# A change to a kernel

A Trainium2 kernel in raw Bass. Each change is traced through the code before it is run; then its result is given, and at the end why.

## The inputs

From the reference program:

~~~python
D_MODEL = 1024
BATCH = 1
SEQ = 256
DEPTH = 2
CHUNK = 64
Q_BLOCK = 128
EPS = 1e-6
A_HEADS = 4
A_DK = 64
A_DV = 2 * A_DK
B_HEADS = 4
B_DH = 64
IDX_HEADS = 8
IDX_DIM = 32
DSA_TOPK_MAX = 256
C_HEADS = 4
C_Q_LORA = 256
C_KV_LORA = 128
C_NOPE = 32
C_ROPE = 16
C_DV = 64
ROPE_THETA = 10000.0
REL_BUCKETS = 32
REL_MAX_DIST = 128
N_GROUPS = 4
EXPERTS_PER_GROUP = 8
N_EXPERTS = N_GROUPS * EXPERTS_PER_GROUP
TOP_K_IN_GROUP = 2
D_EXPERT = 512
MOE_BLOCK = 256
IN_SPLITS = (A_HEADS * 2 * A_DK, A_HEADS * 2 * A_DK, A_HEADS * A_DV,
             B_HEADS * B_DH, B_HEADS * B_DH, B_HEADS * B_DH,
             IDX_HEADS * IDX_DIM, IDX_DIM, IDX_HEADS,
             C_Q_LORA, C_KV_LORA, C_ROPE)
D_IN = sum(IN_SPLITS)
D_MIX = A_HEADS * A_DV + B_HEADS * B_DH + C_HEADS * C_DV
kernel_name = "hymba_style_diff_dsa_mla_hiermoe"
_drawn_inputs = setup_inputs
def setup_inputs(seed: int = 0) -> dict:
    key = jax.random.key(seed)
    ks = jax.random.split(key, 24)
    f32 = jnp.float32
    def nrm(k, shape, scale):
        return jax.random.normal(k, shape, f32) * scale
    def gain(k, shape):
        return 1.0 + 0.02 * jax.random.normal(k, shape, f32)
    return {
        "x": nrm(ks[0], (BATCH, SEQ, D_MODEL), 1.0),
        "w_in": nrm(ks[1], (DEPTH, D_MODEL, D_IN), D_MODEL ** -0.5),
        "w_out": nrm(ks[2], (DEPTH, D_MIX, D_MODEL), D_MIX ** -0.5),
        "norm_mix": gain(ks[3], (DEPTH, D_MODEL)),
        "norm_ffn": gain(ks[4], (DEPTH, D_MODEL)),
        "rel_bias": nrm(ks[5], (REL_BUCKETS, A_HEADS + B_HEADS), 0.5),
        "lam_q1": nrm(ks[6], (DEPTH, A_DK), 0.1),
        "lam_k1": nrm(ks[7], (DEPTH, A_DK), 0.1),
        "lam_q2": nrm(ks[8], (DEPTH, A_DK), 0.1),
        "lam_k2": nrm(ks[9], (DEPTH, A_DK), 0.1),
        "diff_subln": gain(ks[10], (DEPTH, A_DV)),
        "mla_q_norm": gain(ks[11], (DEPTH, C_Q_LORA)),
        "mla_kv_norm": gain(ks[12], (DEPTH, C_KV_LORA)),
        "w_uq": nrm(ks[13], (DEPTH, C_Q_LORA, C_HEADS * (C_NOPE + C_ROPE)), C_Q_LORA ** -0.5),
        "w_ukv": nrm(ks[14], (DEPTH, C_KV_LORA, C_HEADS * (C_NOPE + C_DV)), C_KV_LORA ** -0.5),
        "w_group": nrm(ks[15], (DEPTH, D_MODEL, N_GROUPS), D_MODEL ** -0.5),
        "b_group": nrm(ks[16], (DEPTH, N_GROUPS), 0.01),
        "w_expert": nrm(ks[17], (DEPTH, D_MODEL, N_EXPERTS), D_MODEL ** -0.5),
        "b_expert": nrm(ks[18], (DEPTH, N_EXPERTS), 0.01),
        "w_gate": nrm(ks[19], (DEPTH, N_EXPERTS, D_MODEL, D_EXPERT), D_MODEL ** -0.5),
        "w_up": nrm(ks[20], (DEPTH, N_EXPERTS, D_MODEL, D_EXPERT), D_MODEL ** -0.5),
        "w_down": nrm(ks[21], (DEPTH, N_EXPERTS, D_EXPERT, D_MODEL), D_EXPERT ** -0.5),
        "norm_final": gain(ks[22], (D_MODEL,)),
    }
def setup_inputs(seed=0):
    import zlib
    import numpy as np
    out = dict(_drawn_inputs(seed))
    spreads = {}
    factors = {'mla_q_norm': 4.51,
     'mla_kv_norm': 3.78,
     'b_group': 4.081,
     'b_expert': 3.679,
     'norm_final': 8.009,
     'lam_q2': 4.663}
    for name, (base, spread) in spreads.items():
        noise = np.random.default_rng([zlib.crc32(name.encode()), seed]).standard_normal(out[name].shape)
        drawn = base * np.exp(spread * noise) if base else spread * noise
        out[name] = __import__('jax').numpy.asarray(drawn.astype(out[name].dtype))
    for name, factor in factors.items():
        out[name] = (out[name] * factor).astype(out[name].dtype)
    return out
~~~

## The kernel

This version passes the check below. Parts that the changes do not touch are left out, as marked.

~~~python
import math
from contextlib import ExitStack
import numpy as np
import concourse.bass as bass
from concourse import mybir
ALU = mybir.AluOpType
ACT = mybir.ActivationFunctionType
AX = mybir.AxisListType
F32 = mybir.dt.float32
BF16 = mybir.dt.bfloat16
U32 = mybir.dt.uint32
I32 = mybir.dt.int32
P = 128
D_MODEL, SEQ, DEPTH, CHUNK = 1024, 256, 2, 64
EPS = 1e-6
A_HEADS, A_DK = 4, 64
# ... lines 17 to 23 left out
N_GROUPS, PER_GROUP, D_EXPERT = 4, 8, 512
N_EXPERTS = N_GROUPS * PER_GROUP
R_EXP = 8
R_COLS = R_EXP + N_EXPERTS
TOK = SEQ // P
KD = D_MODEL // P
KE = D_EXPERT // P
SLOTS, ALL_SLOTS = 8, 11
SLOT = KD * 512
CAP = 32
QUAD = P // CAP
HALF = D_EXPERT // 2
BODY = 8
ROUNDS = N_EXPERTS // BODY
EXTRA = (8, 9, 10)
# ... lines 39 to 60 left out
RMS = 7
# ... lines 62 to 86 left out
    half = REL_BUCKETS // 2
# ... lines 88 to 101 left out
def freed_in_order():
    order = []
    for m in range(ROUNDS):
        last, at_end = m == ROUNDS - 1, (m + 1) * BODY - 1
# ... lines 106 to 139 left out
def at(layer, per_layer, n):
    return layer * per_layer + n
class Own:
    def __init__(self, eng, sem):
        self.eng, self.sem, self.n = eng, sem, 0
        eng.sem_clear(sem)
    def mark(self, ins):
        ins.then_inc(self.sem, 1)
        self.n += 1
        return self.n
    def after(self, n=None):
        self.eng.wait_ge(self.sem, self.n if n is None else n)
    def link(self, ins):
        self.mark(ins)
        self.after()
# ... lines 155 to 158 left out
def trunk(nc, x_d, w_in, w_out, norm_mix, norm_ffn, rel_bias, lam_q1, lam_k1, lam_q2, lam_k2,
# ... lines 160 to 162 left out
    bias_d = nc.dram_tensor("bias_rows", (P, 8 * SEQ), F32, kind="Internal")
    ctx = ExitStack()
    with ctx:
        def sb(name, n, dt=F32):
            return ctx.enter_context(nc.sbuf_tensor(name, [P, n], dt))[:, :]
        def sem(name):
            return ctx.enter_context(nc.semaphore(name))
# ... lines 170 to 176 stand in the diff
        pgt_ps = pv[:, 1, 2 * P:(2 + TOK) * P]
        ring = sb("ring", SLOTS * SLOT).rearrange("p (s n) -> p s n", s=SLOTS)
        x = sb("x", TOK * D_MODEL).rearrange("p (t f) -> p t f", t=TOK)
        rows = sb("rows", TOK * D_MODEL).rearrange("p (t f) -> p t f", t=TOK)
        xT = sb("xT", KD * SEQ).rearrange("p (j s) -> p j s", j=KD)
        lam_in = sb("lam_in", 4 * A_DK).rearrange("p (v d) -> p v d", v=4)
        lam_product = sb("lam_product", A_DK)
        gain_T = sb("gain_T", DEPTH * KD).rearrange("p (l j) -> p l j", l=DEPTH)
        bias = sb("bias", 9 * SEQ).rearrange("p (h k) -> p h k", h=9)
# ... lines 186 to 190 left out
        gain_end = lowrank[:, 0:D_MODEL]
# ... lines 192 to 204 left out
        zeros = sb("zeros", P + 512, BF16)
# ... lines 206 to 213 left out
        def take(n):
            taken[0] += n
            assert taken[0] <= arena.shape[1]
            return arena[:, taken[0] - n:taken[0]]
# ... lines 218 to 233 left out
        score = (take(P), take(2 * P))
        ik4 = logit[:, 1, 0:TOK * P].rearrange("p (t n) -> p t n", t=TOK)
        diag = logit[:, 0, 0:TOK * P].rearrange("p (t s) -> p t s", t=TOK)
        gain_ffn = zT_flat[:, 2048:2048 + D_MODEL]
        weighted = zT_flat[:, 0:D_MODEL]
        junk = rows[:, 1, 0:512]
        extra = (arena[:, ARENA - SLOT:], arena[:, ARENA - 2 * SLOT:ARENA - SLOT],
                 (x.rearrange("p t f -> p (t f)"), bias[:, 0:8, :].rearrange("p h k -> p (h k)")))
        taken[0] = 0
# ... lines 243 to 249 stand in the diff
        pgate = take(TOK * P).rearrange("p (t e s) -> p t e s", t=TOK, e=QUAD)
        pgT = take(2 * TOK * P).rearrange("p (b t s) -> p b t s", b=2, t=TOK)
        hid = take(2 * P).rearrange("p (b c h s) -> p b c h s", b=2, c=HALF // P, h=2)
        e_neg = take(P).rearrange("p (c n) -> p c n", c=HALF // P)
        one0 = take(N_EXPERTS)
        cnt = take(N_EXPERTS)
        flags = take(N_EXPERTS * MORE)
        codes = take(OVER)
        assert taken[0] <= 2048 + D_MODEL
# ... lines 259 to 287 left out
        bias_out, bias_back, x_weighted, sums_open, rows_ready = sem("bias_out"), sem("bias_back"), sem("x_weighted"), sem("sums_open"), sem("rows_ready")
        sums_zeroed, upper_spent, upper_in = sem("sums_zeroed"), sem("upper_spent"), sem("upper_in")
# ... lines 290 to 296 left out
        gain_in, small_in, final_in = sem("gain_in"), sem("small_in"), sem("final_in")
        end_weighted, hn_upper_ready = sem("end_weighted"), sem("hn_upper_ready")
        router_in = sem("router_in")
        ssq_ready, rms_ready, pads_ready = sem("ssq_ready"), sem("rms_ready"), sem("pads_ready")
# ... lines 301 to 303 left out
        lg_done, lg_read, pv_done, pv_read = sem("lg_done"), sem("lg_read"), sem("pv_done"), sem("pv_read")
# ... lines 305 to 311 stand in the diff
        chosen0_ready, picked0 = sem("chosen0_ready"), sem("picked0")
        chosen_ready, pos_done, over_ready = sem("chosen_ready"), sem("pos_done"), sem("over_ready")
        pick_ready, pgate_ready, pgt_read = sem("pick_ready"), sem("pgate_ready"), sem("pgt_read")
        wide_done, wide_read = sem("wide_done"), sem("wide_read")
        gu_done, gu_read, h_done, neg_exped, hid_ready = (
            sem("gu_done"), sem("gu_read"), sem("h_done"), sem("neg_exped"), sem("hid_ready"))
        acc_done = sem("acc_done")
        o_pick, o_pgt_read, o_wide, o_wide_read, o_gu, o_gu_read, o_h, o_neg, o_hid, o_comb = (
            sem(f"over_{n}") for n in ("pick", "pgt_read", "wide", "wide_read", "gu", "gu_read", "h",
                                       "neg", "hid", "comb"))
        own_dve, own_over, own_pool = sem("own_dve"), sem("own_over"), sem("own_pool")
# ... lines 323 to 348 left out
        def load_small(eng, l):
# ... lines 350 to 361 left out
            for dst, src in loads:
                eng.dma_start(dst, src).then_inc(small_in, 16)
        def load_router(eng, l):
# ... lines 365 to 371 left out
            for dst, src in loads:
                eng.dma_start(dst, src).then_inc(router_in, 16)
        block = ctx.enter_context(nc.Block())
        @block.sync
        def _(sp):
# ... lines 377 to 383 left out
            for l in range(DEPTH):
# ... lines 385 to 407 left out
                for m in range(ROUNDS):
# ... lines 409 to 426 left out
                    for c in order_of(m):
                        e, part = chunks_of(m)[c]
# ... lines 429 to 432 left out
                        if m == 0 and c == 5:
                            sp.wait_ge(lg_done, at(l, NS, 8))
                            sp.dma_start(gain_ffn, bcast_row(norm_ffn, l, D_MODEL)).then_inc(gain_f_in, 16)
                            if l == DEPTH - 1:
                                sp.dma_start(gain_end, bass.AP(norm_final.tensor, norm_final.offset, [[0, P], [1, D_MODEL]])
                                             ).then_inc(final_in, 16)
                        i, fill = HOME[m * 3 * BODY + c]
                        s = slot_of(l, i)
                        if m == 0 and c == REFILL[0]:
                            pieces = [(n % 3, l * N_EXPERTS + n // 3, slot_of(l, HOME[n][0])) for n in REFILL]
                            for a, b in ((0, 2), (2, 4), (4, KD)):
                                if b < KD:
                                    sp.wait_ge(steps_used, at(l, 2, b // 2))
                                else:
                                    sp.wait_ge(gu_done, at(l, ROUNDS * BODY, 1))
# ... lines 448 to 452 left out
                        if m == 0 and c == BEHIND_OUT:
                            sp.wait_ge(upper_spent, l + 1)
                            sp.dma_start(chunk(s, 512)[:, KD // 2:], (gate_v, up_v)[part][e][:, KD // 2:]).then_inc(upper_in, 16)
                        sp.wait_ge(slot_free[s], at(l, FILLS[s], fill))
                        if m == 0 and c in EXTRA[0:2]:
                            sp.wait_ge(ssq_ready, l * RMS + 5)
                        if m == 0 and c == EXTRA[2]:
                            sp.wait_ge(sums_open, l + 1)
# ... lines 461 to 472 left out
                        if m == 0 and c == EXTRA[1]:
                            if l < 1:
                                sp.wait_ge(bias_out, 16)
                            e, part = chunks_of(m)[EXTRA[2]]
                            w = (gate_v, up_v, down_v)[part][l * N_EXPERTS + e]
                            sp.dma_start(pieces_of(ALL_SLOTS - 1, part)[1], w[:, KD // 2:]).then_inc(slot_full[ALL_SLOTS - 1], 16)
# ... lines 479 to 487 left out
            for t in range(TOK):
                sp.wait_ge(hn_ready, t + 1)
                sp.wait_ge(hn_upper_ready, t + 1)
                sp.dma_start(out_tiled[t], rows[:, t, :]).then_inc(out_done, 16)
            sp.wait_ge(out_done, 16 * TOK)
        @block.gpsimd
        def _(pool):
# ... lines 495 to 504 left out
            def rms_of(own, base, n, a, b, add_eps=False):
                pool.wait_ge(ssq_ready, base + n)
# ... lines 507 to 514 left out
            for l in range(DEPTH):
# ... lines 516 to 521 left out
                own.after()
                pool.sem_inc(pads_ready, 1)
                rms_of(own, base, 3, 2, 6)
                if l < 1:
                    pool.wait_ge(bias_in, 16)
                    nc.gpsimd.memset(bias[0:64, 0:8, SEQ - CHUNK:], NEG).then_inc(bias_ready, 1)
                rms_of(own, base, 4, 6, 10)
                rms_of(own, base, 5, 10, 14)
                rms_of(own, base, 6, 14, 15)
# ... lines 531 to 537 stand in the diff
                nc.gpsimd.tensor_tensor(rms[:, t:t + 1], mean[:, t:t + 1], con[:, C_HALF:C_HALF + 1], ALU.pow
                                        ).then_inc(rms_ready, 1)
        @block.scalar
        def _(act):
            def copy(out, in_, **k):
                return nc.scalar.activation(out, in_, ACT.Copy, **k)
            def square_sums(l):
                for t in range(TOK):
                    if l == 0:
# ... lines 547 to 552 stand in the diff
            act.dma_start(gain_T, norm_mix.rearrange("l (p j) -> p l j", j=KD)).then_inc(gain_in, 16)
            act.dma_start(onehot, onehot_d).then_inc(tables_in, 16)
            act.dma_start(table, rel_bias).then_inc(tables_in, 16)
            act.dma_start(gain_R, ffn_blocks_d.rearrange("p (l j) -> p l j", l=DEPTH)).then_inc(gain_r_in, 16)
            def store_lines():
                act.wait_ge(line_done, 1)
                copy(lines, pv[:, 0, 0:LINE]).then_inc(line_copied, 1)
                act.wait_ge(line_copied, 1)
                act.dma_start(bass.AP(lines_d, 0, [[8 * LINE, P], [LINE, 8], [1, LINE]]), spread(lines, 1, 8)).then_inc(lines_out, 16)
            def load_bias():
                act.wait_ge(lines_out, 16)
                act.dma_start(bias[:, 0:8, :], bass.AP(lines_d, P - 1, [[LINE - 1, P], [P * LINE, 8], [1, SEQ]])).then_inc(bias_in, 16)
            for l in range(DEPTH):
# ... lines 566 to 576 left out
                def pair(i, frees=None):
                    copy(zT[:, i:i + 2, :], pj_wait(frees).rearrange("p (i s) -> p i s", i=2)).then_inc(pj_read, 1)
# ... lines 579 to 594 left out
                def turned(s):
# ... lines 596 to 600 left out
                    copy(pT[:, s % 2, 0:n], src[:, 0:n]).then_inc(tr_read, 1)
                def mixT(t):
# ... lines 603 to 608 left out
                    copy(xT[:, 0:4, t * P:(t + 1) * P], src.rearrange("p (j s) -> p j s", j=4), scale=gsub).then_inc(read, 1)
                square_sums(l)
                if l == 0:
                    act.wait_ge(tables_in, 32)
                    copy(table_wide.rearrange("b (h c) -> b h c", h=8), spread(table, 2, P // 8)).then_inc(table_spread, 1)
                for t in range(TOK):
                    src = pj_wait(0 if t == TOK - 1 else None)[:, 0:R5]
                    act.wait_ge(rms_ready, l * RMS + t + 1)
# ... lines 617 to 620 left out
                    copy(r5[:, t, :], src, scale=rms[:, t:t + 1]).then_inc(pj_read, 1)
# ... lines 622 to 631 left out
                copy(zT[:, 14, :], pj_wait()[:, 0:SEQ]).then_inc(pj_read, 1)
                dots_out(0); dots_out(1)
                copy(bv, pj_wait(1).rearrange("p (t n) -> p t n", t=TOK)).then_inc(pj_read, 1)
# ... lines 635 to 639 left out
                for t in range(TOK):
                    copy(cT[:, :, t * P:(t + 1) * P], tr_wait()[:, 0:3 * P].rearrange("p (k s) -> p k s", k=3)
# ... lines 642 to 646 left out
                for dst in (qcT, kcT):
                    copy(dst, tr_wait().rearrange("p (g s) -> p g s", g=2)).then_inc(tr_read, 1)
                map_pair(0); exp(0); exp(1)
                map_pair(4); turned(0); turned(1); exp(2); exp(3)
                copy(av[:, 0, :], pj_wait()).then_inc(pj_read, 1)
# ... lines 652 to 654 left out
                copy(av[:, 1, :], pj_wait(5)).then_inc(pj_read, 1)
                turned(10); turned(11); exp(12); exp(13); turned(12); turned(13)
                mixT(0)
                exp(14); exp(15); turned(14); turned(15)
# ... lines 659 to 667 stand in the diff
                for t in range(TOK):
                    here = slice(t * P, (t + 1) * P)
                    if t == 0:
                        router_in_T(1, xT[:, 0:4, here], tr[:, 0])
# ... lines 672 to 678 stand in the diff
                    act.wait_ge(x_weighted, at(l, TOK, t + 1))
                    act.wait_ge(rms_ready, l * RMS + 6 + t)
                    for half in range(2):
                        p = slice(64 * half, 64 * half + 64)
                        copy(rows[:, t, :].rearrange("q (j p) -> q p j", j=KD)[:, p, :],
                             weighted[:, 512 * half:512 * half + 512].rearrange("q (p j) -> q p j", j=KD),
# ... lines 685 to 691 stand in the diff
                    act.wait_ge(emax_ready, at(l, TOK, t + 1))
                    nc.scalar.activation(ge[:, t:t + 1], shifted[:, t:t + 1], ACT.Exp).then_inc(eexped, 1)
                def neg_exp(b):
                    return nc.scalar.activation(e_neg, h_ps[:, :, 0:2, :].rearrange("p c h s -> p c (h s)"),
# ... lines 696 to 710 stand in the diff
                    def products_out(e):
                        act.wait_ge(gu_done, at(r, BODY, e + 1))
                        consumed(e, 0)
                        consumed(e, 1)
                        copy(h_rows, gu_ps).then_inc(gu_read, 1)
                    def exponent(e):
# ... lines 717 to 723 stand in the diff
                        done = act.value_load(over_n_i[0:1, 0:1], min_val=0, max_val=MOST_OVER * DEPTH)
                        more = act.value_load(over_n_i[0:1, 1:2], min_val=0, max_val=MOST_OVER)
                        with act.If(more > 0):
                            with act.Fori(0, more) as k:
                                i = done + k
                                act.wait_ge(o_wide, i * 2 + 1)
                                copy(xg[:, :, 0:CAP], wide_ps[:, 0:KD * CAP].rearrange("p (j s) -> p j s", j=KD)
                                     ).then_inc(o_wide_read, 1)
                                act.wait_ge(o_gu, i + 1)
                                copy(h_rows, gu_ps).then_inc(o_gu_read, 1)
# ... lines 734 to 740 stand in the diff
                    for e in range(1, BODY - 1):
                        if m == ROUNDS - 1 and e == BODY - 2:
# ... lines 743 to 748 left out
                        if e == QUAD - 1:
                            gathered(1)
                    if m < ROUNDS - 1:
                        y_out(BODY - 2)
                    products_out(BODY - 1)
                    exponent(BODY - 1)
# ... lines 755 to 769 stand in the diff
            v = nc.vector
            own = Own(dve, own_dve)
            own.mark(v.memset(over_n_f, 0.0))
            own.after()
            dve.wait_ge(consts_in, 16)
            for l in range(DEPTH):
                own = Own(dve, own_dve)
                rbase = l * RMS
# ... lines 778 to 800 left out
                dve.sem_inc(ssq_ready, 1)
# ... lines 802 to 913 left out
                def finish(s):
# ... lines 915 to 917 left out
                    dst = rows[:, t, P * i:P * i + P]
# ... lines 919 to 931 left out
                def mix_norm(t):
                    dve.wait_ge(rms_ready, rbase + (4 + t))
                    dst = rows[:, t, 0:512].rearrange("p (h d) -> p h d", h=A_HEADS)
# ... lines 935 to 956 left out
                def part(t, half):
                    return x[:, t, 512 * half:512 * half + 512]
# ... lines 959 to 1029 left out
                squares(1, 0, 512).then_inc(ssq_ready, 1)
# ... lines 1031 to 1051 left out
                def hidden(b, ready, turned):
# ... lines 1053 to 1058 left out
                    v.tensor_copy(pgT[:, b].rearrange("p t s -> p (t s)"), pgt_ps).then_inc(turned, 1)
                for m in range(ROUNDS):
# ... lines 1061 to 1073 left out
                    if m == ROUNDS - 1:
# ... lines 1075 to 1078 left out
                        with dve.If(more > 0):
                            with dve.Fori(0, more) as k:
# ... lines 1081 to 1093 left out
                                dve.wait_ge(o_comb, i + 1)
# ... lines 1095 to 1118 left out
                    for e in range(BODY):
                        dve.wait_ge(neg_exped, at(r, BODY, e + 1))
                        hidden(e % 2, hid_ready, pgt_read)
                        if e == QUAD - 3:
                            select(1)
                        if e == QUAD - 1:
# ... lines 1125 to 1150 stand in the diff
            mm, turn_ = nc.tensor.matmul, nc.tensor.transpose
            pe.sem_inc(over_free, 1)
            pe.wait_ge(zero_ready, 1)
            for l in range(DEPTH):
# ... lines 1155 to 1167 left out
                def turn_x(t, half):
                    bank = tr_bank() if t == 0 else lg[:, half]
# ... lines 1170 to 1187 left out
                def pair(i, c):
                    bank = pj_bank()
                    columns(bank[:, 0:SEQ], weights(i)[:, :, c:c + P])
                    columns(bank[:, SEQ:2 * SEQ], weights(i)[:, :, c + P:c + 2 * P]).then_inc(pj_done, 1)
# ... lines 1192 to 1208 left out
                def turn_p(s):
                    kind, i, t = STEPS[s]
                    pe.wait_ge(mixed_p, at(l, NS, s + 1))
                    bank = tr_bank()
# ... lines 1213 to 1215 left out
                def values_pair(s):
# ... lines 1217 to 1220 left out
                    bank = pv[:, use_of(s) % 2]
# ... lines 1222 to 1230 left out
                def values(s):
# ... lines 1232 to 1234 left out
                    bank = pv[:, use_of(s) % 2]
                    for k in range(t + 1):
                        ins = mm(bank[:, 0:P], pT[:, s % 2, k * P:(k + 1) * P], av[:, k, i * P:(i + 1) * P],
                                 start=(k == 0), stop=(k == t))
                    ins.then_inc(pv_done, 1)
                for _ in range(8 if l == 0 else 4):
                    mm(tr[:, 0], zeros[:, 0:P], zeros[:, P:P + 512], start=True, stop=True)
                if l == 0:
                    pe.wait_ge(consts_in, 16)
                def turn_in(t):
                    if l == 0:
# ... lines 1246 to 1251 stand in the diff
                        ins.then_inc(xt_done, 1)
# ... lines 1253 to 1256 left out
                if l == 0:
                    for _ in range(3):
                        mm(lg[:, 0], zeros[:, 0:P], zeros[:, P:P + 512], start=True, stop=True)
                for t in range(TOK):
                    bank = pj_bank()
# ... lines 1262 to 1279 left out
                if l == 0:
                    pe.wait_ge(tables_in, 32)
                    pe.wait_ge(table_spread, 1)
                    mm(pv[:, 0, 0:LINE], table_wide, onehot, start=True, stop=True).then_inc(line_done, 1)
                pe.wait_ge(xs_ready, at(l, TOK, TOK))
                def turn_keys():
                    bank = pj_bank()
# ... lines 1287 to 1312 left out
                for t in range(TOK):
                    pe.wait_ge(cn_ready, at(l, 2, t + 1))
                    bank = tr_bank()
# ... lines 1316 to 1318 left out
                columns(bq_bank[:, SEQ:2 * SEQ], weights(2)[:, :, P:2 * P]).then_inc(pj_done, 1)
# ... lines 1320 to 1328 left out
                mm(pv[:, 1, 0:384], cT[:, 2, 0:P], wukv, start=True, stop=True).then_inc(pv_done, 1)
                index_dots(6)
                pe.wait_ge(pv_read, at(l, PV_USES, 1))
                mm(pv[:, 0, 0:384], cT[:, 2, P:2 * P], wukv, start=True, stop=True).then_inc(pv_done, 1)
                pair(2, BK - BQ)
                pe.wait_ge(qk_ready, l + 1)
                for pad in (qpad, kpad):
                    bank = tr_bank()
# ... lines 1337 to 1349 left out
                bank = pj_bank()
# ... lines 1351 to 1359 left out
                columns(map_bank[:, SEQ:2 * SEQ], weights(4)[:, :, 3 * P:4 * P]).then_inc(pj_done, 1)
# ... lines 1361 to 1374 left out
                def turn_mix(t):
                    pe.wait_ge(mix_ready, at(l, 2, t + 1))
# ... lines 1377 to 1379 left out
                def out_upper(t, half):
                    arrived(6 + half)
                    if t == 1:
                        pe.wait_ge(x_added, at(l, PARTS, 2 - half))
# ... lines 1384 to 1388 left out
                def out_lower(t, half):
# ... lines 1390 to 1396 left out
                    ins.then_inc(wo_done, 1)
                def turn_xn(t, half):
                    pe.wait_ge(x_added, at(l, PARTS, 2 + t))
# ... lines 1400 to 1405 left out
                def out_last(upper):
                    if upper:
                        pe.wait_ge(x_added, at(l, PARTS, 2))
                    for i, bank in enumerate((pj[:, 0, 0:SEQ], tr[:, 0, 0:SEQ])):
# ... lines 1410 to 1415 left out
                        if not upper:
                            ins.then_inc(wo_done, 1)
                            if i == 0:
                                router(1, 1, True)
                def turn_last(i):
                    pe.wait_ge(x_added, at(l, PARTS, 4 + i))
# ... lines 1422 to 1448 left out
                def gather_first(t, j0, j1):
                    for j in range(j0, j1):
# ... lines 1451 to 1458 stand in the diff
                turn_xn(0, 0)
# ... lines 1460 to 1465 left out
                mm(pv[:, 0, 64:96], tri, chosen[:, 0, :], start=True, stop=True)
                mm(pv[:, 0, 96:128], ones, chosen[:, 0, :], start=False, stop=False, skip_group_check=True
                   ).then_inc(pos_done, 1)
# ... lines 1469 to 1488 stand in the diff
                mm(pv[:, 1, 64:96], ones, chosen[:, 0, :], start=True, stop=False)
                mm(pv[:, 1, 64:96], ones, chosen[:, 1, :], start=False, stop=True).then_inc(cnt_done, 1)
                def gather(n):
                    last = []
                    for j in range(KD):
                        for t in range(TOK):
                            ins = mm(wide_ps[:, j * n:(j + 1) * n], rows[:, t, j * P:(j + 1) * P], pick[:, t, 0:n],
# ... lines 1496 to 1499 left out
                def gate_up(gate, up, c, other_half=0, signal=False):
                    for j in range(KD):
                        if j == KD // 2 and other_half:
                            pe.wait_ge(wide_read, other_half)
                        for i in range(4):
                            w = (gate, up)[i // 2][j].rearrange("p (d c) -> p d c", c=KE)[:, :, KE // 2 * (i % 2):KE // 2 * (i % 2) + KE // 2]
                            ins = mm(gu_ps[i * CAP:(i + 1) * CAP, :], xg[:, j, c:c + CAP], w,
                                     start=(j == 0), stop=(j == KD - 1), tile_position=(0, i * CAP),
                                     skip_group_check=True)
# ... lines 1509 to 1511 left out
                def turns(i):
# ... lines 1513 to 1515 left out
                    for t in range(TOK):
                        for k in range(KE):
# ... lines 1518 to 1535 stand in the diff
                    def landed(c):
# ... lines 1537 to 1541 left out
                        elif n == SPLIT:
# ... lines 1543 to 1551 left out
                    def tokens(q):
# ... lines 1553 to 1555 left out
                        if q == 1:
                            pe.wait_ge(wide_read, at(r, WIDE, gather_use(1) - 1))
                        if m == 0 and q == 0:
                            for half in range(2):
                                gather_first(TOK - 1, 4 * half, 4 * half + 4).then_inc(wide_done, 1)
                        else:
                            for ins in gather(P):
                                ins.then_inc(wide_done, 1)
                    def spot(e, part):
                        return chunks_of(m).index((e, part))
                    def products(e):
                        q, i, c = e // QUAD, e % QUAD, spot(e, 0)
                        if i == 0:
                            pe.wait_ge(wide_read, at(r, WIDE, gather_use(q)))
                        gate_up(landed(c), landed(c + 1), i * CAP,
                                at(r, WIDE, gather_use(q) + 1) if i == 0 else 0, m == 0 and e == 0).then_inc(gu_done, 1)
# ... lines 1572 to 1579 left out
                    def down_of(e):
                        c = spot(e, 2)
# ... lines 1582 to 1595 stand in the diff
                        pe.wait_ge(over_ready, l + 1)
                        pe.sem_inc(passed["pe"], 1)
                        done = pe.value_load(over_n_i[0:1, 0:1], min_val=0, max_val=MOST_OVER * DEPTH)
                        more = pe.value_load(over_n_i[0:1, 1:2], min_val=0, max_val=MOST_OVER)
                        with pe.If(more > 0):
                            with pe.Fori(0, more) as k:
                                i = done + k
                                pe.wait_ge(o_pick, i + 1)
                                gather(CAP)[1].then_inc(o_wide, 1)
                                pe.wait_ge(o_wide_read, i * 2 + 1)
# ... lines 1606 to 1609 left out
                                pe.wait_ge(o_gu_read, i + 1)
                                turns(0).then_inc(o_h, 1)
# ... lines 1612 to 1625 stand in the diff
                    for e in range(1, BODY - 1):
                        early = m == ROUNDS - 1 and e == BODY - 2
                        if early:
                            down_of(e - 1)
                            add(e - 1)
                        products(e)
                        if not early:
                            down_of(e - 1)
# ... lines 1634 to 1644 left out
                    else:
                        products(BODY - 1)
                        turned(BODY - 1)
                        down_of(BODY - 2)
                    add(BODY - 2)
                    down_of(BODY - 1)
                    add(BODY - 1)
# ... lines 1652 to 1658 stand in the diff
    return 12 + s + (s >= MIX_TURN)
# ... lines 1660 to 1668 stand in the diff
        "diff_subln", "mla_q_norm", "mla_kv_norm", "w_uq", "w_ukv", "w_group", "b_group", "w_expert",
        "b_expert", "w_gate", "w_up", "w_down", "norm_final"]
# ... lines 1671 to 1685 left out
~~~

## The check

Each version is built for the chip and then run in the instruction-level simulator with its race detector on. The run must end, and the outputs must be finite and agree with the reference within bounds. A version can fail by a data race, a semaphore race, a deadlock, NaN or inf, wrong values, a read of memory that it has not written, or a refusal by the build. The simulator fills memory that was never written with NaN and refuses most reads of bytes that still belong to an earlier tile.

## Change 1, to the kernel above

~~~diff
--- before.py
+++ after.py
@@ -170,7 +170,8 @@
         def psum(name):
             return ctx.enter_context(nc.psum_tensor(name, [P, 2, 512], F32))[:, :, :]
         pj, lg, tr, pv = psum("pj"), psum("lg"), psum("tr"), psum("pv")
-        acc = ((lg[:, 0], lg[:, 1]), (pj[:, 0], pj[:, 1]))
+        sums = (pj[:, 0], pj[:, 1], lg[:, 0], lg[:, 1])
+        acc = tuple(tuple(bank[:, :, SEQ * t:SEQ * (t + 1)] for bank in (pj, lg)) for t in range(TOK))
         wide_ps = tr.rearrange("p a b -> p (a b)")
         gu_ps = pv[:, 0, 0:HALF]
         h_ps = pv[:, 1, 0:2 * P].rearrange("p (c h s) -> p c h s", c=HALF // P, h=4)
@@ -243,7 +244,7 @@
         xg = xT.rearrange("p j s -> p (j s)")[:, 0:KD * P].rearrange("p (j s) -> p j s", j=KD)
         mixT_up = rows[:, :, 512:].rearrange("p t (j s) -> p t j s", j=KD // 2)
         h_rows = take(HALF)
-        y = take(D_MODEL)
+        y = take(D_MODEL)[:, 0:D_MODEL // QUAD]
         xnT_up = zT_flat[:, 1024:2048].rearrange("p (t j s) -> p t j s", t=TOK, j=KD // 2)
         pick = take(TOK * P).rearrange("p (t s) -> p t s", t=TOK)
         spent = extra[0][:, 0:TOK * D_MODEL]
@@ -305,7 +306,8 @@
         qk_ready, index_used, maxed, exped, mixed_p = (
             sem("qk_ready"), sem("index_used"), sem("maxed"), sem("exped"), sem("mixed_p"))
         mix_turned, mix_read = sem("mix_turned"), sem("mix_read")
-        mix_ready, wo_done, x_added, x_summed = sem("mix_ready"), sem("wo_done"), sem("x_added"), sem("x_summed")
+        mix_ready, wo_done, x_added = sem("mix_ready"), sem("wo_done"), sem("x_added")
+        x_summed, x_copied = sem("x_summed"), sem("x_copied")
         xnT_done, xnT_read = sem("xnT_done"), sem("xnT_read")
         router_done, gmax_ready, gexped, emax_ready, eexped = (
             sem("router_done"), sem("gmax_ready"), sem("gexped"), sem("emax_ready"), sem("eexped"))
@@ -531,7 +533,7 @@
                 rms_of(own, base, 7, 15, 16)
             own = Own(pool, own_pool)
             for t in range(TOK):
-                pool.wait_ge(ssq_ready, DEPTH * RMS + TOK + t + 1)
+                pool.wait_ge(ssq_ready, DEPTH * RMS + 2 * t + 2)
                 pool.sem_inc(passed["pool"], 1)
                 own.link(nc.gpsimd.tensor_scalar(mean[:, t:t + 1], ssq[:, 2 * t:2 * t + 1], ssq[:, 2 * t + 1:2 * t + 2], EPS,
                                                  ALU.add, ALU.add))
@@ -547,6 +549,7 @@
                         act.wait_ge(x_in[t], 16)
                     else:
                         act.wait_ge(x_summed, at(l - 1, TOK, t + 1))
+                        act.wait_ge(x_copied, at(l - 1, TOK, t + 1))
                     nc.scalar.activation(spent[:, t * D_MODEL:(t + 1) * D_MODEL], x[:, t, :],
                                          ACT.Square, accum_out=ssq[:, t:t + 1]).then_inc(ssq_ready, 1)
             act.dma_start(con[:, 0:C_FIRST], consts_d[:, 0:C_FIRST]).then_inc(consts_in, 16)
@@ -659,9 +662,9 @@
                 mixT(1)
                 assert n_pj[0] == PJ_EV and n_tr[0] == TR_EV, (n_pj, n_tr)
                 def open_sum(t, half):
-                    act.wait_ge(sums_zeroed, at(l, 4, (3 + half, 2 - half)[t]))
+                    act.wait_ge(sums_zeroed, at(l, 4, 2 + 2 * half))
                     act.wait_ge(x_added, at(l, PARTS, (2, PARTS)[t] if half == 0 else 2 + t))
-                    return copy(acc[t][half], x[:, t, 512 * half:512 * half + 512])
+                    return copy(acc[t][half], x[:, t, 512 * half:512 * half + 512].rearrange("p (i c) -> p i c", i=2))
                 def router_in_T(n, dst, src):
                     act.wait_ge(xnT_done, at(l, PARTS, n))
                     copy(dst, src.rearrange("p (j s) -> p j s", s=P)).then_inc(xnT_read, 1)
@@ -672,7 +675,6 @@
                         router_in_T(2, xnT_up[:, t], tr[:, 1])
                     else:
                         router_in_T(3, xnT_up[:, t], pj[:, 1])
-                        open_sum(1, 1)
                         router_in_T(4, xT[:, 0:2, here], tr[:, 1, 0:SEQ])
                         router_in_T(5, xT[:, 2:4, here], tr[:, 0, 0:SEQ])
                         open_sum(1, 0)
@@ -685,7 +687,8 @@
                              scale=rms[:, 14 + t:15 + t]).then_inc(rows_ready, 1)
                     if t == 1:
                         open_sum(0, 0)
-                        open_sum(0, 1).then_inc(sums_open, 1)
+                        open_sum(0, 1)
+                        open_sum(1, 1).then_inc(sums_open, 1)
                     act.wait_ge(gmax_ready, at(l, TOK, t + 1))
                     nc.scalar.activation(gexp[:, 4 * t:4 * t + 4], glog[:, t, 0:4], ACT.Exp,
                                          bias=ngmax[:, t:t + 1], accum_out=gsum[:, t:t + 1]).then_inc(gexped, 1)
@@ -696,15 +699,10 @@
                                                 ACT.Exp, scale=-1.0)
                 for m in range(ROUNDS):
                     r = l * ROUNDS + m
-                    def wide(n, *dst, down_of=None):
+                    def gathered(q):
                         for half in range(2):
-                            act.wait_ge(wide_done, at(r, WIDE, n + half))
-                            if half == 1 and down_of is not None:
-                                consumed(down_of, 2)
-                            copy(dst[half], tr[:, half]).then_inc(wide_read, 1)
-                    def gathered(q):
-                        wide(gather_use(q), *(xg[:, 4 * h:4 * h + 4, :].rearrange("p j s -> p (j s)")
-                                              for h in range(2)))
+                            act.wait_ge(wide_done, at(r, WIDE, gather_use(q) + half))
+                            copy(xg[:, 4 * half:4 * half + 4, :].rearrange("p j s -> p (j s)"), tr[:, half]).then_inc(wide_read, 1)
                     def consumed(e, part):
                         n = m * 3 * BODY + chunks_of(m).index((e, part))
                         act.sem_inc(slot_free[slot_of(l, HOME[n][0])], 1)
@@ -717,7 +715,9 @@
                         act.wait_ge(h_done, at(r, BODY, e + 1))
                         neg_exp(e % 2).then_inc(neg_exped, 1)
                     def y_out(e):
-                        wide(y_use(e), y[:, 0:512], y[:, 512:], down_of=e)
+                        act.wait_ge(wide_done, at(r, WIDE, y_use(e)))
+                        consumed(e, 2)
+                        copy(y, tr[:, 0, 0:SEQ]).then_inc(wide_read, 1)
                     if m == ROUNDS - 1:
                         act.wait_ge(over_ready, l + 1)
                         act.sem_inc(passed["act"], 1)
@@ -734,7 +734,7 @@
                                 act.wait_ge(o_h, i + 1)
                                 neg_exp(0).then_inc(o_neg, 1)
                                 act.wait_ge(o_wide, i * 2 + 2)
-                                copy(y, wide_ps).then_inc(o_wide_read, 1)
+                                copy(y, tr[:, 0, 0:SEQ]).then_inc(o_wide_read, 1)
                     gathered(0)
                     products_out(0)
                     exponent(0)
@@ -755,15 +755,18 @@
                     if m == ROUNDS - 1:
                         y_out(BODY - 2)
                     y_out(BODY - 1)
-            for half in range(2):
-                for t in range(TOK):
-                    act.wait_ge(acc_done, at(DEPTH - 1, 2 * TOK, half * TOK + t + 1))
-                    nc.scalar.activation(spent[:, (2 * t + half) * 512:(2 * t + half + 1) * 512], acc[t][half],
+                act.wait_ge(acc_done, at(l, 2 * TOK, 2 * TOK))
+                if l < DEPTH - 1:
+                    for t in range(TOK):
+                        copy(x[:, t, 512:].rearrange("p (i c) -> p i c", i=2), acc[t][1]).then_inc(x_copied, 1)
+            for t in range(TOK):
+                for half in range(2):
+                    nc.scalar.activation(spent[:, (2 * t + half) * 512:(2 * t + half + 1) * 512].rearrange("p (i c) -> p i c", i=2), acc[t][half],
                                          ACT.Square, scale=D_MODEL ** -0.5, accum_out=ssq[:, 2 * t + half:2 * t + half + 1]
                                          ).then_inc(ssq_ready, 1)
             for t in range(TOK):
                 act.wait_ge(rms_ready, DEPTH * RMS + t + 1)
-                act.wait_ge(end_weighted, TOK + t + 1)
+                act.wait_ge(end_weighted, 2 * t + 2)
                 copy(rows[:, t, 512:], rows[:, t, 512:], scale=rms[:, t:t + 1]).then_inc(hn_upper_ready, 1)
         @block.vector
         def _(dve):
@@ -1125,26 +1128,22 @@
                             weigh_picked(1)
                     dve.wait_ge(pgt_read, at(r, BODY, BODY))
                     dve.sem_inc(passed["dve"], 1)
-                own = Own(dve, own_dve)
-                for half in range(2):
+                dve.wait_ge(acc_done, at(l, 2 * TOK, 2 * TOK))
+                if l < DEPTH - 1:
                     for t in range(TOK):
-                        if l == DEPTH - 1:
-                            dve.wait_ge(ssq_ready, DEPTH * RMS + half * TOK + t + 1)
-                        else:
-                            dve.wait_ge(acc_done, at(l, 2 * TOK, half * TOK + t + 1))
-                        if l == DEPTH - 1:
-                            if half == 0 and t == 0:
-                                dve.wait_ge(final_in, 16)
-                            v.tensor_tensor(rows[:, t, 512 * half:512 * half + 512], acc[t][half],
-                                            gain_end[:, 512 * half:512 * half + 512], ALU.mult).then_inc(end_weighted, 1)
-                        elif half == 0:
-                            own.mark(v.tensor_copy(part(t, half), acc[t][half]))
-                        else:
-                            v.tensor_copy(part(t, half), acc[t][half]).then_inc(x_summed, 1)
-                own.after()
+                        v.tensor_copy(part(t, 0).rearrange("p (i c) -> p i c", i=2), acc[t][0]).then_inc(x_summed, 1)
+                    dve.wait_ge(x_summed, at(l, TOK, TOK))
+                    dve.wait_ge(x_copied, at(l, TOK, TOK))
+                else:
+                    dve.wait_ge(final_in, 16)
+                    for t in range(TOK):
+                        for half in range(2):
+                            dve.wait_ge(ssq_ready, DEPTH * RMS + 2 * t + half + 1)
+                            v.tensor_tensor(rows[:, t, 512 * half:512 * half + 512].rearrange("p (i c) -> p i c", i=2), acc[t][half],
+                                            gain_end[:, 512 * half:512 * half + 512].rearrange("p (i c) -> p i c", i=2), ALU.mult).then_inc(end_weighted, 1)
             for t in range(TOK):
                 dve.wait_ge(rms_ready, DEPTH * RMS + t + 1)
-                dve.wait_ge(end_weighted, t + 1)
+                dve.wait_ge(end_weighted, 2 * t + 1)
                 v.tensor_scalar(rows[:, t, 0:512], rows[:, t, 0:512], rms[:, t:t + 1], None, ALU.mult).then_inc(hn_ready, 1)
         @block.tensor
         def _(pe):
@@ -1246,6 +1245,7 @@
                         pe.wait_ge(x_in[t], 16)
                     else:
                         pe.wait_ge(x_summed, at(l - 1, TOK, t + 1))
+                        pe.wait_ge(x_copied, at(l - 1, TOK, t + 1))
                     for half in range(2):
                         for j in range(4):
                             ins = turn_((tr, pv)[t][:, half, j * P:(j + 1) * P], x_steps[:, t, 4 * half + j], ident)
@@ -1451,8 +1451,8 @@
                         ins = mm(wide_ps[:, j * P:(j + 1) * P], rows[:, t, j * P:(j + 1) * P], pick[:, t, :],
                                  start=(t == 0 and j % (KD // 2) == 0), stop=(t == TOK - 1), skip_group_check=True)
                     return ins
-                def zero_sum(t, half):
-                    mm(acc[t][half], zeros[:, 0:P], zeros[:, P:P + 512], start=True, stop=False,
+                def zero_sum(i):
+                    mm(sums[i], zeros[:, 0:P], zeros[:, P:P + 512], start=True, stop=False,
                        skip_group_check=True).then_inc(sums_zeroed, 1)
                 out_upper(1, 1)
                 turn_mix(1)
@@ -1469,20 +1469,20 @@
                 turn_xn(1, 1)
                 out_last(False)
                 turn_last(0)
-                zero_sum(1, 1)
-                zero_sum(1, 0)
+                zero_sum(1)
+                zero_sum(0)
                 turn_last(1)
                 router(1, 0, False)
                 pe.wait_ge(picked0, l + 1)
                 pe.wait_ge(rows_ready, at(l, 2 * TOK, 2))
                 gather_first(0, 0, KD)
-                zero_sum(0, 0)
-                zero_sum(0, 1)
+                zero_sum(2)
+                zero_sum(3)
                 for _ in range(2):
                     mm(tr[:, 0], zeros[:, 0:P], zeros[:, P:P + 512], start=False, stop=False, skip_group_check=True)
                 def keep_warm(n):
                     for _ in range(n):
-                        mm(acc[0][0], zeros[:, 0:P], zeros[:, P:P + 512], start=False, stop=False,
+                        mm(sums[0], zeros[:, 0:P], zeros[:, P:P + 512], start=False, stop=False,
                            skip_group_check=True)
                 pe.wait_ge(chosen_ready, l + 1)
                 mm(pv[:, 0, 96:128], tri, chosen[:, 1, :], start=False, stop=True, skip_group_check=True).then_inc(pos_done, 1)
@@ -1518,18 +1518,21 @@
                             ins = mm(pgt_ps[k * CAP:(k + 1) * CAP, t * P:(t + 1) * P], pgate[:, t, i, :], ident,
                                      start=True, stop=True, tile_position=(0, k * CAP), skip_group_check=True)
                     return ins
-                def down(rows_of, b, half):
+                def down(rows_of, b):
                     for k in range(KE):
-                        ins = mm(tr[k * CAP:(k + 1) * CAP, half], hid[:, b, k % 2, k // 2, :],
-                                 rows_of[k][:, 512 * half:512 * half + 512],
-                                 start=True, stop=True, tile_position=(0, k * CAP), skip_group_check=True)
+                        for i in range(4):
+                            ins = mm(tr[i * CAP:(i + 1) * CAP, 0, 0:SEQ], hid[:, b, k % 2, k // 2, :],
+                                     rows_of[k][:, SEQ * i:SEQ * (i + 1)], start=(k == 0), stop=(k == KE - 1),
+                                     tile_position=(0, i * CAP), skip_group_check=True)
                     return ins
-                def scatter(b, half, last=False):
+                def scatter(b, last=False):
                     for t in range(TOK):
-                        ins = mm(acc[t][half], pgT[:, b, t, :], y[:, 512 * half:512 * half + 512],
-                                 start=False, stop=last, skip_group_check=True)
-                        if last:
-                            ins.then_inc(acc_done, 1)
+                        for i in range(4):
+                            r = slice(i * CAP, (i + 1) * CAP)
+                            ins = mm(sums[i][:, SEQ * t:SEQ * (t + 1)], pgT[r, b, t, :], y[r, :],
+                                     start=False, stop=last, tile_position=(i * CAP, 0), skip_group_check=True)
+                            if last and t == TOK - 1:
+                                ins.then_inc(acc_done, 1)
                     return ins
                 for m in range(ROUNDS):
                     r = l * ROUNDS + m
@@ -1582,14 +1585,11 @@
                         rows_of = landed(c)
                         pe.wait_ge(hid_ready, at(r, BODY, e + 1))
                         pe.wait_ge(wide_read, at(r, WIDE, y_use(e) - 1))
-                        for half in range(2):
-                            down(rows_of, e % 2, half).then_inc(wide_done, 1)
+                        down(rows_of, e % 2).then_inc(wide_done, 1)
                     def add(e):
                         pe.wait_ge(pgt_read, at(r, BODY, e + 1))
                         pe.wait_ge(wide_read, at(r, WIDE, y_use(e)))
-                        scatter(e % 2, 0, m == ROUNDS - 1 and e == BODY - 1)
-                        pe.wait_ge(wide_read, at(r, WIDE, y_use(e) + 1))
-                        scatter(e % 2, 1, m == ROUNDS - 1 and e == BODY - 1)
+                        scatter(e % 2, m == ROUNDS - 1 and e == BODY - 1)
                     if m == 0:
                         pe.wait_ge(sums_open, l + 1)
                     if m == ROUNDS - 1:
@@ -1612,14 +1612,12 @@
                                 pe.wait_ge(o_hid, i + 1)
                                 pe.wait_ge(over_full[2], i * 16 + 16)
                                 rows_of = [down_chunk(ring[:, slot_of(l, 2), :])[:, k] for k in range(KE)]
-                                down(rows_of, 0, 0)
-                                down(rows_of, 0, 1).then_inc(o_wide, 1)
+                                down(rows_of, 0).then_inc(o_wide, 1)
                                 pe.wait_ge(o_wide, i * 2 + 2)
                                 pe.sem_inc(over_free, 1)
                                 pe.wait_ge(o_wide_read, i * 2 + 2)
                                 pe.wait_ge(o_pgt_read, i + 1)
-                                scatter(0, 0)
-                                scatter(0, 1).then_inc(o_comb, 1)
+                                scatter(0).then_inc(o_comb, 1)
                     tokens(0)
                     products(0)
                     turned(0)
@@ -1652,7 +1650,7 @@
 ARENA = 12480
 SMALL = 9
 ROUTING = 4
-WIDE = 2 * (2 + BODY)
+WIDE = 2 * 2 + BODY
 PAIRS = 4
 PV_USES = 3 + PAIRS + NS // 2
 def turn_of(s):
@@ -1660,9 +1658,9 @@
 def use_of(s):
     return 3 + (s // 2 if s < 2 * PAIRS else s - PAIRS)
 def gather_use(q):
-    return 1 if q == 0 else 3 + 2 * (QUAD - 1)
+    return 1 if q == 0 else 3 + QUAD - 1
 def y_use(e):
-    return 3 + 2 * e if e < QUAD - 1 else 5 + 2 * e
+    return 3 + e if e < QUAD - 1 else 5 + e
 def bcast_row(d, l, n):
     return d[l].unsqueeze(0).to_broadcast([P, n])
 _INS = ["x", "w_in", "w_out", "norm_mix", "norm_ffn", "rel_bias", "lam_q1", "lam_k1", "lam_q2", "lam_k2",
~~~

### Trace

1. Diff, in order.
- `acc` becomes `[P,2,256]` views: half 0 in both `pj` banks, half 1 in both `lg` banks, with token tile t at columns 256t. `sums` names the four banks.
- `y` shrinks to 256 columns.
- `x_copied` is added. The pool's wait becomes `2*t+2`. `square_sums` and `turn_in` also wait on `x_copied`.
- `open_sum` gets new wait values, and `open_sum(1,1)` moves last and carries `sums_open`.
- `wide` is folded into `gathered`. `y_out` copies `tr[:,0,0:256]` once, and so does the overflow path.
- The layer end is split: DVE takes half 0 and ACT half 1. The final squares and weighting run t outer, half inner.
- `zero_sum(i)` and `keep_warm` use `sums`.
- `down` uses four column tiles with k accumulated. `scatter` uses four row tiles.
- `WIDE`, `gather_use` and `y_use` are renumbered.

2. Algebra of `down` and `scatter`. Bank `sums[i]` should hold model columns 256i to 256i+255. `acc[t][half]` indexed by i is bank 2·half+i, and `x[...512*half...]` split `(i c)` gives columns 512·half+256i. These agree. `down` writes `tr[i*CAP:(i+1)*CAP, 0, 0:SEQ]` from `rows_of[k][:, 256i:256i+256]`, contracting over 128 partitions for k=0..3. So partition 32i+s holds slot s, columns 256i onward, fully summed. `scatter` multiplies `pgT[r,b,t,:]` by `y[r,:]` into `sums[i]`. The turns write `pgt_ps[k*CAP:(k+1)*CAP, ...]` from `pgate[:, t, i, :]` for every k, so each quadrant holds the same gate block. The product is right.

3. Does k-outer, i-inner order in `down` clear another group's written bits? `start=(k == 0)` clears bank tr0 only in the quadrants written, as the Trainium skill's PSUM page states. The four tiles occupy four quadrants, so each group keeps its bits.

4. Do the row tiles of `scatter` meet in one bank? The PSUM page forbids different row tiles writing one bank at once. Row tile 32i writes only `sums[i]`, for t=0 and t=1. No two row tiles share a bank. The operands start at partitions 0, 32, 64 and 96 and match `tile_position=(i*CAP, 0)`. The output spans 128 partitions and 256 fp32 within one bank. This closes as legal.

5. Zeroing. PE issues zeros for banks pj1, pj0, lg0, lg1, so `sums_zeroed` runs 4l+1 to 4l+4 in that order. `open_sum(*,0)` waits 4l+2 (both pj), and `open_sum(*,1)` waits 4l+4 (both lg). Zeroing covers all 512 columns with `start=True`, setting every bit, so later `start=False` matmuls add to ACT's data. The first half-0 call waits for `PARTS`, so x is complete. PE reaches zero 4 after `picked0` and `rows_ready` 2, neither of which needs the calls at t == 1. No cycle appears.

6. Does `keep_warm` on pj0 race with ACT opening pj? Its calls are not printed. It is defined after the zeroing, and the first statement after it is the wait on `chosen_ready`. ACT opens all sums before its t=1 wait on `gmax_ready` and the exponentials that follow. The printed order therefore places the calls after `chosen_ready`, though the chain through the DVE choice is left out. From `tokens(0)` on, `sums_open` orders everything. The increment now sits on the last of the four writes, and ACT is strict FIFO. SP's refill of x waits on the same semaphore, after the last read of x.

7. Wide counts. `WIDE` is 12. Gather 0 uses 1 and 2. y 0, 1, 2 use 3, 4, 5. `gather_use(1)` is 6, covering 6 and 7. y 3 to 7 use 8 to 12. `tokens(1)` waits 5, which is y 2 read. `down_of(3)` waits 7 and `down_of(7)` waits 11. `add(7)` waits 12. In round r every value shifts by 12r. ACT performs two copies per gather and one per y, totalling 12.

8. Is the single `y` overwritten too early? `y_out(e+1)` waits for `down(e+1)`, and the printed tail is `add(BODY - 2)`, `down_of(BODY - 1)`, `add(BODY - 1)`; the early branch also adds before the next down. The TensorE page says matmuls complete in program order, so scatter e has finished. `consumed(e, 2)` follows the wait for the only `wide_done`, after all reads of the down weights. Overflow keeps two `o_wide` counts per trip: one from the gather, one from `down`.

9. `acc_done` rises at t == 1 for i=0..3, four per layer, matching `2 * TOK`. Layer 0: ACT reads lg and writes x columns 512 up; DVE reads pj and writes columns 0 to 511. Banks and bytes are disjoint. Consumers wait on both counters, and DVE waits for all four copies. The dropped `Own` had only the removed marks to serve; the next layer makes its own.

10. PE in layer 1: `turn_in(0)` needs count 1 of both and `turn_in(1)` count 2, after which all old sums are read. The projection's `pj_bank()` loop follows the `turn_in` definition; the calling lines are left out. The printed text shows no pj or lg write at l=1 ahead of them, since the `lg[:, 0]` warm-up is under `l == 0`.

11. Final counts. ACT squares (0,0), (0,1), (1,0), (1,1), raising `ssq_ready` to DEPTH·RMS+1 to +4. The pool needs +2 then +4. DVE weighs in the same order behind each count, giving `end_weighted` 1 to 4. Lower scaling waits 1 and 3; upper waits 2 and 4. All match.

12. Can ACT and DVE read one bank together at the end? Before, the four final reads used four banks. Now (0,0) and (1,0) both read the pj banks. DVE's (0,0) starts after ACT's first square; ACT's third square reads pj without waiting for `end_weighted`. Nothing printed orders these two reads. The PSUM page counts reads against reads on one bank and quadrant as a collision. Only time separates them: ACT must first finish the lg square with its accumulator output, about the length of DVE's 512-element product. Bytes are disjoint and both accesses are reads, so an ordinary data race does not exist. On silicon a collision is possible; whether the check reports a read pair is not shown.

13. Operand legality. ACT and DVE take three-dimensional fp32 PSUM patterns with a 512-element step across two banks; later dims stay in the partition. DVE's product has one PSUM input. Both shapes are `[P,2,256]`.

14. Arithmetic, counts, buffer reuse and row tiling all close. The one open place is step 12, a read pair without values at stake unless timed as a collision. The riskiest new writes, the row-tiled scatters, close on `sums[i]` belonging to row tile i. The forecast is a pass, with a bank conflict as the main alternative.

Verdict before the run: it passes the check (chance of passing: 62 in 100).

### Result

The version failed with a data race.

~~~text
PsumBankConflict: PSUM bank conflict (core 0): DVE READ(pj) and the earlier Activation READ(pj) both use PSUM bank 0, partitions 0-31, and nothing orders them: the earlier instruction is Activation instruction #456 and engine DVE is only synchronized with Activation instructions through #454.
Prior Instruction I-2051 : ACT Activation out=[dt.float32@arena_set+9408:[[12480, 128], [1, 512]], dt.float32@ssq_set+2:[[17, 128], [1, 1]]] in=[dt.float32@pj_set+256:[[1024, 128], [512, 2], [1, 256]], 0, 0.03125, 0] func=ActivationFunctionType.Square  update:S[ssq_ready]++1
Current Instruction I-4135 : DVE TensorTensor wait:S[ssq_ready]>=15 out=[dt.float32@rows_set:[[2048, 128], [1, 512]]] in=[dt.float32@pj_set:[[1024, 128], [512, 2], [1, 256]], dt.float32@lowrank_set:[[1152, 128], [1, 512]]] op=AluOpType.mult  update:S[end_weighted]++1
~~~

## Trying a fix

Step 12 found it: instruction #456 is ACT's square (1,0), and `ssq_ready` >= 15 orders DVE's product (0,0) only through #454. On `lg`, product (0,1) and square (1,1) pair alike. Squares of tile 1 must wait for tile 0's product of the same half.

~~~diff
--- before.py
+++ after.py
@@ -762,4 +762,6 @@
             for t in range(TOK):
                 for half in range(2):
+                    if t > 0:
+                        act.wait_ge(end_weighted, 2 * (t - 1) + half + 1)
                     nc.scalar.activation(spent[:, (2 * t + half) * 512:(2 * t + half + 1) * 512].rearrange("p (i c) -> p i c", i=2), acc[t][half],
                                          ACT.Square, scale=D_MODEL ** -0.5, accum_out=ssq[:, 2 * t + half:2 * t + half + 1]
~~~

Square (1,0) waits for `end_weighted` 1 and square (1,1) for 2, so each bank pair passes from ACT to DVE, back to ACT, then to DVE. The two products awaited need only `ssq_ready` 15 and 16 and `final_in`, whose load was issued earlier, so no cycle forms. No count changes. The first fault came after layer 0's end had run; the short closing stretch could still hide another. Chance of passing: 90 in 100.

The patched version passed the check.

The run confirms that with the two waits on `end_weighted` the kernel passes the check; it was not run on a chip. The patch cures the fault. Neither the `pj` wait nor the `lg` wait was tested alone. It gives up the overlap of each tile 1 square with tile 0's product of the same half, and tile 1's squares now also depend on `final_in` through DVE. All of change 1 stays.

## Why change 1 failed

The deciding rule comes from the Trainium skill's PSUM page: two engines on one bank and quadrant at the same time conflict, reads against reads included, whatever the bytes. In the old kernel each `acc[t][half]` had its own bank, and DVE waited for that bank's square.

On a chip an overlap would raise `PSUM_COLLISION` and mostly return wrong data, so harm is possible whenever the two reads meet (not run).

The trace in hindsight. Step 12 found the exact pair and said "Nothing printed orders these two reads", but then set the pair aside with "an ordinary data race does not exist". That holds for the bytes, which are disjoint, but a bank conflict does not depend on them. It left open whether the check reports a read pair, although the PSUM page counts reads against reads; the check reported the pair, and the result files it under data races. Its remark that the lg square lasts about as long as DVE's product is no ordering either.

Step 14 carried this into its forecast. It called step 12 "The one open place", which misses a second pair, and it forecast a pass although the pair had no ordering.

Step 12 also stopped at one pair. The same loops leave a second pair open in the `lg` banks, between ACT's square of `acc[1][1]` and DVE's product on `acc[0][1]`, since DVE's wait reaches no further than the second square. The message does not name that pair. Step 11's counts are correct, but they show only that each wait is met. The patched version orders both pairs.

To carry over. When a change packs several accumulators into one PSUM bank, check every two accesses by different engines to one bank and 32-partition quadrant: TensorE writes, and ScalarE and VectorE reads and writes. Each such pair must be ordered, whichever comes first. A per-tile wait that sufficed with one tile per bank may no longer do so, and neither disjoint columns nor read-only access excuses the pair.
